# A change to a kernel

A Trainium2 kernel in raw Bass for eight cores. Each change is traced through the code before it is run; then its result is given, and at the end why.

## The inputs

From the reference program:

~~~python
D_MODEL = 1024
BATCH = 1
SEQ = 16384
DEPTH = 1
DEC_BATCH = 2
DEC_SEQ = 8192
PAST_LEN = 128
N_GROUPS = 3
WINDOWS = (128, 512, 2048)
DILATIONS = (1, 4, 16)
HEADS_PER_GROUP = 8
HEAD_DIM = 64
ATTN_WIDTH = HEADS_PER_GROUP * HEAD_DIM
QKV_WIDTH = N_GROUPS * ATTN_WIDTH
CONV_WIDTH = 512
CONV_K = 3
N_BRANCH = 2
IN_WIDTH = 3 * QKV_WIDTH + ATTN_WIDTH + 4 * CONV_WIDTH + N_BRANCH * D_MODEL
RMS_EPS = 1e-6
NEG_BIG = -1e30
kernel_name = "hybrid_dilated_attn_shortconv_encoder"
def setup_inputs(seed: int = 0) -> dict:
    key = jax.random.key(seed)
    ks = jax.random.split(key, 10)
    f32 = jnp.float32
    x_prompt = jax.random.normal(ks[0], (BATCH, SEQ, D_MODEL), f32)
    x_sample = jax.random.normal(ks[1], (DEC_BATCH, DEC_SEQ, D_MODEL), f32)
    norm_g = 1.0 + 0.02 * jax.random.normal(ks[2], (DEPTH, D_MODEL), f32)
    w_in = jax.random.normal(ks[3], (DEPTH, D_MODEL, IN_WIDTH), f32) * D_MODEL ** -0.5
    b_gate = 0.01 * jax.random.normal(ks[4], (DEPTH, N_BRANCH * D_MODEL), f32)
    conv_w = jax.random.normal(ks[5], (DEPTH, CONV_K, CONV_WIDTH), f32) * CONV_K ** -0.5
    w_attn_out = jax.random.normal(ks[6], (DEPTH, ATTN_WIDTH, D_MODEL), f32) * ATTN_WIDTH ** -0.5
    w_conv_out = jax.random.normal(ks[7], (DEPTH, CONV_WIDTH, D_MODEL), f32) * CONV_WIDTH ** -0.5
    w_o = jax.random.normal(ks[8], (DEPTH, D_MODEL, D_MODEL), f32) * D_MODEL ** -0.5
    final_g = 1.0 + 0.02 * jax.random.normal(ks[9], (D_MODEL,), f32)
    return {"x_prompt": x_prompt, "x_sample": x_sample, "norm_g": norm_g, "w_in": w_in,
            "b_gate": b_gate, "conv_w": conv_w, "w_attn_out": w_attn_out,
            "w_conv_out": w_conv_out, "w_o": w_o, "final_g": final_g}
~~~

## The kernel

This version passes the check below. Parts that the changes do not touch are left out, as marked.

~~~python
import contextlib
import numpy as np
import ml_dtypes
import concourse.bass as bass
import concourse.mybir as mybir
from concourse.bass_utils import run_bass_kernel_spmd
F32 = mybir.dt.float32
BF16 = mybir.dt.bfloat16
AF = mybir.ActivationFunctionType
ALU = mybir.AluOpType
NCORES = 8
D = 1024
INW = 9216
TOK_CORE = 4096
NOWN = 2048
XROWS = 6144
OWN0 = 1024
EPS = 1e-6
DIL = (1, 4, 16)
KTN = (17, 20, 32)
KOV = (1, 4, 16)
VB_T = 192
NT = XROWS // 128
WT = XROWS
X_BYTES = 84224
C_Q, C_K, C_V, C_ZA, C_HC, C_GB, C_GC, C_ZB, C_G = 0, 1536, 3072, 4608, 5120, 5632, 6144, 6656, 7168
CF_HB, CF_CW, CF_FL, CF_BG, CF_MH = 0, 16, 28, 32, 48
# ... lines 28 to 35 left out
    for t, base in enumerate((-64, 64)):
# ... lines 37 to 49 left out
class View:
    def __init__(self, ap2d):
        self.t = ap2d.tensor
        self.off = ap2d.offset
        self.ps = ap2d.ap[0][0]
        self.base = ap2d
    def ap(self, col, dims, p0=0, npart=128):
        return bass.AP(self.t, self.off + p0 * self.ps + col, [[self.ps, npart]] + [list(d) for d in dims])
    def cols(self, c0, n, p0=0, npart=128):
        return self.ap(c0, [[1, n]], p0, npart)
# ... lines 60 to 62 left out
        self.total, self.sent, self.at = 0, 0, {}
        self.h = None
    def plan(self, key):
        self.total += self.step
        self.at[key] = self.total
    def done(self, ins, key):
        self.sent += self.step
        assert self.at[key] == self.sent, (self.name, key)
        ins.then_inc(self.h, self.step)
# ... lines 72 to 75 left out
    def wait_ge(self, sig, value):
        if value <= self.met.get(sig.name, 0):
            return
        self.met[sig.name] = value
        if self.held is not None:
            self.e.wait_ge(*self.held)
        self.held = (sig.h, value)
    def do(self, ins):
        if self.held is not None:
            ins._wait_ge(*self.held)
            self.held = None
        return ins
# ... lines 88 to 92 left out
    def keep(self, ins):
        self.do(ins).then_inc(self.own.h, 1)
        self.n += 1
    def wait_kept(self):
        self.wait_ge(self.own, self.n)
TILES = [8, 9, 10, 11, 7] + list(range(12, 41)) + list(range(0, 7)) + list(range(41, 48))
UNITS = [(hp, h, g) for hp in range(4) for h in range(2) for g in (2, 1, 0)]
# ... lines 100 to 102 left out
NPE = 9
# ... lines 104 to 113 left out
def block_of(u, what):
    hp, h, g = UNITS[u]
    return (hp * 2 + h) * 10 + (9 if what == "za" else 3 * (2 - g) + "qkv".index(what))
# ... lines 117 to 158 left out
    return out
# ... lines 160 to 176 stand in the diff
    def ahead(n):
        while issued[0] < min(taken[0] + n, len(WBLOCKS)):
            out.append(("w", issued[0]))
            issued[0] += 1
    def take(u):
        taken[0] += 4 if UNITS[u][2] == 0 else 3
# ... lines 183 to 233 stand in the diff
        out.append(("out", i, b0))
        mm[0] += 1
        if i:
# ... lines 237 to 248 stand in the diff
    out.append(("fin", 31))
    return out
STAGE_A, STAGE_B, STAGE_C = stage_a(), stage_b(), stage_c()
def x_slot(i):
    return i if i < 8 else 8 + i % 6
class Signals:
    def __init__(self):
        self.made = []
        def S(name, step=1):
            self.made.append(Signal(name, step))
            return self.made[-1]
        self.tr = S("s_tr")
        self.cp = S("s_convproj")
        self.pj = S("s_proj")
        self.sc = S("s_scores")
        self.ov = S("s_values")
        self.gt = S("s_gateproj")
        self.br = S("s_branch")
# ... lines 267 to 270 left out
        self.sz = S("s_silu")
# ... lines 272 to 278 stand in the diff
        self.sq2 = S("s_square_out")
        self.cst = S("s_consts")
        self.nm = S("s_norm")
# ... lines 282 to 284 left out
        self.ed = S("s_edge_dve")
# ... lines 286 to 291 stand in the diff
        self.gst = S("s_ga")
        self.sg = S("s_gated")
        self.mg = S("s_merged")
# ... lines 295 to 304 left out
        self.d_kl, self.d_vl, self.d_ks, self.d_vs = many("d_kl", 2), many("d_vl", 2), many("d_ks", 3), many("d_vs", 3)
        self.d_gst = many("d_gst", 2)
        self.d_la, self.d_lc = many("d_la", 2), many("d_lc", 2)
        self.d_wao, self.d_wco, self.d_gx, self.d_wo = S("d_wao", 16), S("d_wco", 16), many("d_gx", 8), many("d_wo", 8)
        self.d_x3, self.d_y = many("d_x3", 4), many("d_y", 4)
        self.count()
    def count(self):
        self.hT = {}
        self.conv_use, self.piece_use, self.merge_use = [], [], []
        self.step_of = {}
        self.last_piece = {}
        for st in STAGE_A + STAGE_B + STAGE_C:
            kind, a = st[0], st[1:]
            if kind == "load":
                self.d_xa[x_slot(a[0])].plan(a[0])
# ... lines 320 to 372 left out
            elif kind == "ustart":
# ... lines 374 to 377 left out
                    self.d_vl[u % 2].plan(u)
# ... lines 379 to 385 stand in the diff
                g = UNITS[a[0]][2]
                self.d_ks[g].plan(a[0])
                self.d_vs[g].plan(a[0])
            elif kind == "s":
                self.sc.plan(a)
                for hh in range(2):
                    self.ex.plan(a + (hh,))
# ... lines 393 to 415 stand in the diff
                self.d_la[a[0] % 2].plan(a[0])
                self.d_lc[a[0] % 2].plan(a[0])
# ... lines 418 to 428 stand in the diff
                self.d_x3[a[0] % 4].plan(a[0])
# ... lines 430 to 438 left out
        self.fin_no = {key: n for n, key in enumerate(self.gst.at)}
        self.av_no = {key: n for n, key in enumerate(self.ov.at)}
        self.av_keys = list(self.ov.at)
        self.s_no = {key: n for n, key in enumerate(self.sc.at)}
        self.s_keys = list(self.sc.at)
        self.piece_no = {key: n for n, key in enumerate(self.piece_use)}
        self.conv_no = {key: n for n, key in enumerate(self.conv_use)}
        self.merge_no = {key: n for n, key in enumerate(self.merge_use)}
        self.fin_keys = list(self.gst.at)
    def conv_read(self, use):
# ... lines 449 to 460 stand in the diff
def build_program():
# ... lines 462 to 477 left out
    S = Signals()
    with contextlib.ExitStack() as es:
        def sb(name, shape, dt):
            return es.enter_context(nc.sbuf_tensor(name, shape, dt))
        hnT_t = sb("hnT", [128, 8 * WT], BF16)
# ... lines 483 to 492 left out
        hnT, wbf, etv, cf, stat = View(hnT_t[:]), View(wbf_t[:]), View(et_t[:]), View(cf_t[:]), View(stat_t[:])
        patc, patt, ident = View(cbf_t[:, 0:128]), View(patt_t[:]), View(cbf_t[:, 128:256])
        def xb(boff, nbytes, dt):
            a = X_t[:, boff // 2:(boff + nbytes) // 2]
            return View(a.bitcast(F32) if dt == F32 else a)
        def bank(b, nb=1):
            return View(ps_t[:, 512 * b:512 * (b + nb)])
# ... lines 500 to 513 left out
        qt_ = [xb(24576 * i, 4096, BF16) for i in range(2)]
        kt_ = [xb(24576 * i + 4096, 8192, BF16) for i in range(2)]
# ... lines 516 to 536 stand in the diff
            return ct, c, a0, (513 - a0 if c == 7 else 512 - a0)
        def tiles_of(g, quad, bi):
# ... lines 539 to 545 left out
        def spread(g, dst, c, per):
            if g == 0:
                return dst.ap(512 * c, [[1, 512]]), [[1, 512]]
            if g == 1:
# ... lines 550 to 562 stand in the diff
            for st in STAGE_A + STAGE_B + STAGE_C:
                kind, a = st[0], st[1:]
                if kind == "load":
                    i = a[0]
                    if i >= 14:
                        sp.wait_ge(S.nm, S.nm.at[i - 6])
# ... lines 569 to 592 left out
                elif kind == "ustart":
                    u = a[0]
                    hp, h, g = UNITS[u]
                    if h:
# ... lines 597 to 601 left out
                        if u >= 2:
                            sp.wait_ge(S.ov, S.ov.at[u - 2, 7])
                        S.d_vl[u % 2].done(sp.start().dma_start(out=vb_[u % 2].cols(0, KOV[g] * VB_T), in_=v_d[g].ap()), u)
                elif kind == "save":
                    u = a[0]
                    hp, h, g = UNITS[u]
                    t0 = KTN[g] - KOV[g]
                    klast, vlast = unit_ready(u)
                    sp.wait_ge(S.qk, S.qk.at[klast])
                    if hp:
# ... lines 612 to 622 stand in the diff
                    sp.wait_ge(S.gst, S.gst.at[a])
# ... lines 624 to 626 left out
                elif kind == "cw2":
                    sp.wait_ge(S.mk, S.mk.total)
# ... lines 629 to 673 left out
        def gpsimd_program(e):
# ... lines 675 to 688 left out
            for st in STAGE_A + STAGE_B + STAGE_C:
# ... lines 690 to 699 left out
                elif kind == "w":
                    b = a[0]
                    if b < 8:
                        po.wait_ge(S.cp, S.cp.at[S.step_of[b // 4, 7], "edge"])
                    else:
                        po.wait_ge(S.pj, S.pj.at[S.last_piece[b - 8]])
                    weights(S.d_w[b % 8], b, wbf.cols((b % 8) * 1024, 1024), WBLOCKS[b])
                elif kind == "cw1":
                    po.wait_ge(S.ov, S.ov.at[LAST_U - 1, 7])
                    S.d_wao.done(po.start().dma_start(out=wao.ap(0, [[D, 4], [1, D]]),
# ... lines 710 to 720 stand in the diff
                                                             in_=bass.AP(w_o, dt * 128 * D, [[D, 128], [1, D]])), 0)
        def tensor_program(e):
            pe = Lane(e)
            def wait_tokens(t0, n):
                for t in range(t0 // 128, (t0 + n - 1) // 128 + 1):
                    pe.wait_ge(*S.hT[t])
            def project(bk, w, t0, n, c0=0):
                for kt in range(8):
                    ins = pe.do(e.matmul(bank(bk).cols(c0, n), lhsT=w.cols(kt * 128, 128), rhs=hnT.cols(kt * WT + t0, n),
                                         start=(kt == 0), stop=(kt == 7)))
                return ins
            def conv_bank(use):
                n = S.conv_no[use]
                if n >= 6:
                    sig, v = S.conv_read(S.conv_use[n - 6])
                    pe.wait_ge(sig, v)
# ... lines 737 to 744 stand in the diff
                n = S.merge_no[use]
                b = n % 6
                if n >= 6:
                    sig, v = S.merge_read(S.merge_use[n - 6])
                elif b in PB_LAST:
                    sig, v = PB_LAST[b]
                else:
                    sig, v = S.ex, S.ex.total
                pe.wait_ge(sig, v)
                return b
            def piece_weights(b):
                pe.wait_ge(S.d_w[b % 8], S.d_w[b % 8].at[b])
                return View(wbf_t[:, (b % 8) * 1024:(b % 8 + 1) * 1024])
# ... lines 758 to 779 left out
            for st in STAGE_A:
# ... lines 781 to 792 left out
                elif kind == "edge" or kind == "conv2" and a[0] >= 3:
# ... lines 794 to 797 left out
                    if c in (0, 7):
# ... lines 799 to 801 left out
                        project(b, conv_weights(ct, "hc"), tok, 1, 0)
# ... lines 803 to 809 stand in the diff
                    hp, h, g = UNITS[u]
                    if kind == "q":
                        t0, n = OWN0 + NOWN * h + 512 * a[1], 512
                    else:
                        t0, n = k_start(g, h) + a[1], a[2]
                    wait_tokens(t0, n)
# ... lines 816 to 832 left out
                elif kind == "s":
                    u, i = a
                    hp, h, g = UNITS[u]
                    quad, j = divmod(i, 2)
                    n = S.s_no[a]
                    if i == 0:
                        klast, vlast = unit_ready(u)
# ... lines 840 to 856 stand in the diff
                    S.sc.done(ins, a)
                elif kind == "av":
                    u, i = a
                    hp, h, g = UNITS[u]
                    quad, j = divmod(i, 2)
                    n = S.av_no[a]
# ... lines 863 to 906 stand in the diff
                    m = c % 2
                    w, src = ((wao, GA_[m]), (wco, GC_[m]))[j]
                    pe.wait_ge(*((S.d_wao, 16), (S.d_wco, 16))[j])
                    sig = (S.d_la, S.d_lc)[j][m]
                    pe.wait_ge(sig, sig.at[c])
# ... lines 912 to 916 left out
                elif kind == "out":
# ... lines 918 to 920 left out
                    pe.wait_ge(S.mg, S.mg.at[c, 7])
                    if b0 == 6:
                        if i >= 1:
# ... lines 924 to 929 stand in the diff
                    for nh in range(2):
                        for dt in range(8):
# ... lines 932 to 938 stand in the diff
            ac = Lane(e, S.act_own)
            nstat = [0]
# ... lines 941 to 944 left out
            def copy(out, in_):
                return ac.do(e.activation(out=out, in_=in_, func=AF.Copy))
            for st in STAGE_A:
# ... lines 948 to 962 left out
                elif kind == "conv1":
# ... lines 964 to 973 left out
                    ac.wait_ge(S.cp, S.cp.at[k, "zb"])
                    S.sz.done(ac.do(e.activation(out=sz.base, in_=bank(bz).cols(0, 512), func=AF.Silu)), k)
                elif kind == "conv2":
                    k = a[0]
                    hcs = hcs_[k % 2]
                    if CONV[k][1] in (0, 7):
                        be = (S.conv_no[k, "edge"] + 1) % 6
# ... lines 981 to 993 stand in the diff
                        if kind == "k" and not h2:
                            ac.wait_ge(S.d_ks[g2], S.d_ks[g2].at[u - 2])
                    elif u == 0:
                        ac.wait_ge(S.nm, S.nm.total)
                    else:
                        ac.wait_ge(S.gcs, S.gcs.total)
                    ac.wait_ge(S.pj, S.pj.at[st])
# ... lines 1001 to 1004 left out
# ... lines 1005 to 1034 stand in the diff
                        ac.wait_ge(S.gst, S.gst.at[S.fin_keys[S.fin_no[a] - 2]])
# ... lines 1036 to 1055 stand in the diff
                    if i >= 1:
                        ac.wait_ge(S.sq2, S.sq2.at[i - 1])
                    ac.wait_ge(S.xs, S.xs.at[i])
                    square_sum(x3_[i % 4].base, junk.base, S.sq2, i)
        def vector_program(e):
# ... lines 1061 to 1067 left out
            for st in STAGE_A:
# ... lines 1069 to 1100 left out
                elif kind == "conv2":
# ... lines 1102 to 1129 left out
                    S.gcs.done(dv.do(e.tensor_tensor(out=gcs.cols(0, n), in0=cav, in1=GZ.cols(a0, n), op=ALU.mult)), k)
                    if c < 7:
# ... lines 1132 to 1138 stand in the diff
                    hp, h, g = UNITS[u]
                    nload = KOV[g] if h else 0
                    nt, nov = KTN[g], KOV[g]
                    if u >= 2:
                        dv.wait_ge(S.ov, S.ov.at[u - 2, 7])
                        hp2, h2, g2 = UNITS[u - 2]
                        if not h2:
                            dv.wait_ge(S.d_vs[g2], S.d_vs[g2].at[u - 2])
                    elif u == 0:
                        dv.wait_ge(S.nm, S.nm.total)
# ... lines 1149 to 1151 left out
                    dv.wait_ge(S.cst, S.cst.at["patt"])
# ... lines 1153 to 1168 stand in the diff
                        dv.wait_ge(S.ex, S.ex.at[a + (hh,)])
# ... lines 1170 to 1206 stand in the diff
                                            in1=rsc.cols(0, 512, 64, 64), op=ALU.mult))
                    dv.wait_ge(S.thz, S.thz.at[a])
                    if n >= 2:
                        dv.wait_ge(S.d_gst[k], S.d_gst[k].at[S.fin_keys[n - 2]])
# ... lines 1211 to 1222 stand in the diff
                    S.sg.done(dv.do(e.scalar_tensor_tensor(out=t.base, in0=t.base, scalar=1.0, in1=bank(b).cols(0, 512),
# ... lines 1224 to 1234 stand in the diff
                    dv.wait_ge(S.d_x3[i % 4], S.d_x3[i % 4].at[i])
# ... lines 1236 to 1285 left out
    for (sid, t0, S) in lay:
# ... lines 1287 to 1304 left out
~~~

## The check

Each version is built for the chip and then run in the instruction-level simulator with its race detector on. The run must end, and the outputs must be finite and agree with the reference within bounds. A version can fail by a data race, a semaphore race, a deadlock, NaN or inf, wrong values, a read of memory that it has not written, or a refusal by the build. The simulator fills memory that was never written with NaN and refuses most reads of bytes that still belong to an earlier tile.

## Change 1, to the kernel above

~~~diff
--- before.py
+++ after.py
@@ -160,17 +160,21 @@
 def pieces(u):
     hp, h, g = UNITS[u]
     nload = KOV[g] if h else 0
-    out = [("ustart", u)] + [("q", u, c) for c in range(4)]
+    out = [("q", u, c) for c in range(4)]
     if g == 0:
         out += [("k", u, 128 * h + 512 * c, 512) for c in range(4)]
         if not h:
             out.append(("k", u, 2048, 128))
     else:
         out += [("k", u, 512 * c, 512) for c in range(nload // 4, KTN[g] // 4)]
-    out += [("v", u, t0, min(4, KTN[g] - t0)) for t0 in range(nload, KTN[g], 4)]
-    if not h:
-        out.append(("save", u))
-    return out
+    return out + [("v", u, t0, min(4, KTN[g] - t0)) for t0 in range(nload, KTN[g], 4)]
+def start_unit(u):
+    return [("ustart", u)], [] if UNITS[u][1] else [("save", u)]
+LEAD = 4
+def shares(u, n):
+    first = 6 if u > 0 and UNITS[u - 1][2] == 0 else (n + 3) // 4
+    rest = n - first
+    return [first] + [rest * (b + 1) // 3 - rest * b // 3 for b in range(3)]
 def stage_b():
     out = []
     taken, issued = [0], [4]
@@ -183,51 +187,51 @@
     ahead(4)
     take(0)
     out.append(("etab", 0))
-    out.extend(pieces(0))
-    fin, late = [], []
+    begin, end = start_unit(0)
+    out.extend(begin + pieces(0) + end)
     for u, (hp, h, g) in enumerate(UNITS):
         last = u + 1 == len(UNITS)
         if h == 1 and g == 2 and hp < 3:
             out.append(("etab", hp + 1))
+        if u + 3 == len(UNITS):
+            out.append(("cw3",))
         if last:
-            ahead(7)
-            nxt = []
+            ahead(8)
+            out += [("cw1",), ("chunk", 0)]
+            begin, work, end = [], [("gate", 0, dt, j) for dt in range(LEAD) for j in range(2)], []
         else:
             ahead(4)
             take(u + 1)
-            nxt = pieces(u + 1)
-        def values(i, u=u, g=g):
-            out.append(("av", u, i))
-            if g == 0 and i % 2 == 1:
-                fin.append(("fin1", u, i // 2))
-                fin.append(("fin2", u, i // 2))
-        done = 0
-        for i in range(8):
-            out.append(("s", u, i))
+            begin, end = start_unit(u + 1)
+            work = pieces(u + 1)
+        n = shares(u, len(work))
+        for b in range(4):
+            mine, work = work[:n[b]], work[n[b]:]
+            if b == 3:
+                mine += end
+            if g == 0:
+                mine.append(("za", u, b))
+            fin = (u, b - 1) if g == 0 and b else (u - 1, 3) if g == 2 and u and not b else None
+            out.append(("s", u, 2 * b))
+            if fin and not b:
+                out += [("den",) + fin, ("rec",) + fin + (0,), ("rec",) + fin + (1,)]
+            out.append(("s", u, 2 * b + 1))
             if fin:
-                out.append(fin.pop(0))
-            if i == 0 and late:
-                late.pop()()
-                if last:
-                    out += [("cw1",), ("chunk", 0)]
-            if g == 2:
-                if i == 2:
-                    values(0)
-                    values(1)
-                elif i > 2:
-                    values(i - 1)
-            elif i >= 1:
-                values(i - 1)
-            upto = len(nxt) * (i + 1) // 8
-            out += nxt[done:upto]
-            done = upto
-        late.append(lambda values=values: values(7))
-    late.pop()()
-    out += fin
-    ahead(8)
+                out += [("muls",) + fin] if not b else [("den",) + fin, ("rec",) + fin + (0,)]
+            if b == 1:
+                out += begin
+            out += mine[:-1] + [("av", u, 2 * b)]
+            if fin and b:
+                out.append(("rec",) + fin + (1,))
+            out += mine[-1:] + [("av", u, 2 * b + 1)]
+            if g == 0:
+                out.append(("thz", u, b))
+            if fin and b:
+                out.append(("muls",) + fin)
     return out
 def stage_c():
-    out = [("cw2",), ("chunk", 1), ("x3", 0), ("x3", 1)]
+    last = len(UNITS) - 1
+    out = [("den", last, 3), ("rec", last, 3, 0)]
     mm = [0]
     def tick(b0):
         i = mm[0]
@@ -237,12 +241,18 @@
             out.append(("fin", i - 1))
         if i + 2 < 32:
             out.append(("x3", i + 2))
-    for c in range(8):
-        for dt in range(8):
-            out += [("gate", c, dt, 0), ("gate", c, dt, 1), ("br", c, dt, 0), ("br", c, dt, 1), ("merge", c, dt)]
-            if c > 0 and dt % 2 == 1:
-                tick(6)
-        if c + 2 < 8:
+    for n in range(64):
+        c, dt = divmod(n, 8)
+        out += [("br", c, dt, 0), ("br", c, dt, 1), ("merge", c, dt)]
+        if n == 0:
+            out.append(("rec", last, 3, 1))
+        if n == 1:
+            out += [("muls", last, 3), ("cw2",), ("chunk", 1), ("x3", 0), ("x3", 1)]
+        if n + LEAD < 64:
+            out += [("gate",) + divmod(n + LEAD, 8) + (j,) for j in range(2)]
+        if c > 0 and dt % 2 == 1:
+            tick(6)
+        if dt == 7 and c + 2 < 8:
             out.append(("chunk", c + 2))
     for k in range(4):
         tick((6, 0, 2, 4)[k])
@@ -272,7 +282,7 @@
         self.ea = S("s_edge_act")
         self.qk = S("s_qk")
         self.ex = S("s_exp")
-        self.oa = S("s_acc_act")
+        self.va = S("s_v_act")
         self.dn = S("s_den")
         self.th = S("s_tanh_za")
         self.tg = S("s_tanh_gate")
@@ -286,6 +296,7 @@
         self.gcs = S("s_gcs")
         self.one = S("s_ones")
         self.vb = S("s_v")
+        self.rec = S("s_reciprocal")
         self.mk = S("s_masked")
         self.oacc = S("s_acc_dve")
         self.thz = S("s_silu_za")
@@ -379,7 +390,7 @@
                 self.one.plan(u)
             elif kind in ("q", "k", "v"):
                 self.pj.plan(st)
-                (self.vb if kind == "v" else self.qk).plan(st)
+                self.piece_signal(st).plan(st)
                 self.piece_use.append(st)
                 self.last_piece[block_of(a[0], kind)] = st
             elif kind == "save":
@@ -393,23 +404,29 @@
                     self.mk.plan(a + (hh,))
             elif kind == "av":
                 self.ov.plan(a)
-                (self.oa if UNITS[a[0]][2] == 2 else self.oacc).plan(a)
-            elif kind == "fin1":
+                self.oacc.plan(a)
+            elif kind == "za":
+                self.pj.plan(st)
+                self.piece_use.append(st)
+                self.last_piece[block_of(a[0], "za")] = st
+                self.th.plan(a)
+            elif kind == "thz":
+                self.thz.plan(a)
+            elif kind == "den":
                 self.dn.plan(a)
-                self.pj.plan(("za",) + a)
-                self.piece_use.append(("za",) + a)
-                self.last_piece[block_of(a[0], "za")] = ("za",) + a
-                self.th.plan(a)
-                self.thz.plan(a)
-            elif kind == "fin2":
+            elif kind == "rec":
+                self.rec.plan(a)
+            elif kind == "muls":
                 self.gst.plan(a)
                 self.d_gst[(len(self.gst.at) - 1) % 2].plan(a)
             elif kind == "cw1":
                 self.d_wao.plan(0)
                 self.d_wco.plan(0)
+            elif kind == "cw3":
+                for i in range(8):
+                    self.d_gx[i].plan(0)
             elif kind == "cw2":
                 for i in range(8):
-                    self.d_gx[i].plan(0)
                     self.d_wo[i].plan(0)
                 self.d_fg.plan(0)
             elif kind == "chunk":
@@ -418,11 +435,11 @@
             elif kind == "gate":
                 self.gt.plan(a)
                 self.tg.plan(a)
-                self.merge_use.append(("gate",) + a)
+                (self.piece_use if 8 * a[0] + a[1] < LEAD else self.merge_use).append(st)
             elif kind == "br":
                 self.br.plan(a)
                 self.sg.plan(a)
-                self.merge_use.append(("br",) + a)
+                self.merge_use.append(st)
             elif kind == "merge":
                 self.mg.plan(a)
             elif kind == "x3":
@@ -449,12 +466,17 @@
         k, what = use
         sig = {"hc": self.hc, "gc": self.u, "zb": self.sz, "gb": self.gz, "edge": self.ed}[what]
         return sig, sig.at[k]
+    def piece_signal(self, use):
+        if use[0] == "v":
+            return self.va if UNITS[use[1]][2] == 2 else self.vb
+        return self.qk
     def piece_read(self, use):
-        if use[0] == "v":
-            return self.vb, self.vb.at[use]
         if use[0] == "za":
             return self.thz, self.thz.at[use[1:]]
-        return self.qk, self.qk.at[use]
+        if use[0] == "gate":
+            return self.tg, self.tg.at[use[1:]]
+        sig = self.piece_signal(use)
+        return sig, sig.at[use]
     def merge_read(self, use):
         sig = self.tg if use[0] == "gate" else self.sg
         return sig, sig.at[use[1:]]
@@ -516,21 +538,22 @@
         vb_ = [xb(24576 * i + 12288, 12288, BF16) for i in range(2)]
         vb32_ = [xb(24576 * i + 12288, 12288, F32) for i in range(2)]
         acc = xb(49152, 16384, F32)
-        pr_ = [xb(65536 + 2048 * i, 2048, BF16) for i in range(3)]
+        pr_ = [xb(65536 + 2048 * i, 2048, BF16) for i in range(3)] + [xb(81920, 2048, BF16)]
         rsc_ = [xb(71680 + 2048 * i, 2048, F32) for i in range(2)]
         th_ = [xb(75776 + 2048 * i, 2048, F32) for i in range(2)]
         gst_ = [xb(79872 + 1024 * i, 1024, BF16) for i in range(2)]
         wao, wco = xb(0, 8192, BF16), xb(8192, 8192, BF16)
         GA_ = [xb(16384, 4096, BF16), xb(40960, 4096, BF16)]
         GC_ = [xb(20480, 4096, BF16), xb(45056, 4096, BF16)]
-        gx_ = [xb(24576 + 2048 * i, 2048, BF16) for i in range(8)]
+        gx_ = [View(hnT_t[:, kt * WT:kt * WT + 1024]) for kt in range(8)]
         wo_ = [xb(49152 + 2048 * i, 2048, BF16) for i in range(8)]
         x3_ = [xb(65536 + 4096 * i, 4096, F32) for i in range(4)]
-        tga_ = [View(hnT_t[:, kt * WT + 5120:kt * WT + 6144].bitcast(F32)) for kt in (0, 1)]
-        tgc_ = [View(hnT_t[:, kt * WT + 5120:kt * WT + 6144].bitcast(F32)) for kt in (2, 3)]
+        tg_ = [View(hnT_t[:, kt * WT + 5120:kt * WT + 6144].bitcast(F32)) for kt in range(8)]
         fgV = View(et_t[:, 0:2048].bitcast(F32))
         def mrg(m, dt):
-            return hnT.cols(dt * WT + m * 512, 512)
+            return xb(24576 + (8 * m + dt) * 1024, 1024, BF16).base
+        def tg(c, dt, j):
+            return tg_[(2 * (8 * c + dt) + j) % 8]
         def conv_cols(k):
             ct, c = CONV[k]
             a0 = 1 if c == 0 else 0
@@ -550,13 +573,12 @@
                 return dst.ap(128 * c, [[512, 4], [1, 128]]) if per else dst.ap(512 * c, [[128, 4], [1, 128]]), [[1, 4], [4, 128]]
             return dst.ap(2048 * (c // 4) + 32 * (c % 4), [[128, 16], [1, 32]]), [[1, 16], [16, 32]]
         def unit_ready(u):
-            p = [x for x in pieces(u) if x[0] in "qkv"]
+            p = pieces(u)
             return [x for x in p if x[0] != "v"][-1], [x for x in p if x[0] == "v"][-1]
-        def scores_bank(n):
-            return 2
         SA_LAST = {b: S.conv_read([u for n, u in enumerate(S.conv_use) if (n + 1) % 6 == b][-1]) for b in range(6)}
-        PB_RING = (1, 4, 5, 0)
-        PB_LAST = {b: S.piece_read([u for n, u in enumerate(S.piece_use) if PB_RING[n % 4] == b][-1]) for b in PB_RING}
+        SA_LAST[6], SA_LAST[7] = S.hT[TILES[NPE - 1]], S.hT[TILES[NPE - 2]]
+        PB_RING = (0, 1, 7)
+        PB_LAST = {b: S.piece_read([u for n, u in enumerate(S.piece_use) if PB_RING[n % 3] == b][-1]) for b in PB_RING}
         LAST_U = len(UNITS) - 1
         def sync_program(e):
             sp = Lane(e)
@@ -612,11 +634,11 @@
                         sp.wait_ge(S.d_kl[(u - 3) % 2], S.d_kl[(u - 3) % 2].at[u - 3])
                     S.d_ks[g].done(sp.start().dma_start(out=k_d[g].ap(), in_=kt_[u % 2].cols(t0 * 128, KOV[g] * 128)), u)
                     sp.wait_ge(S.one, S.one.at[u])
-                    sp.wait_ge(S.vb, S.vb.at[vlast])
+                    sp.wait_ge(*S.piece_read(vlast))
                     if hp:
                         sp.wait_ge(S.d_vl[(u - 3) % 2], S.d_vl[(u - 3) % 2].at[u - 3])
                     S.d_vs[g].done(sp.start().dma_start(out=v_d[g].ap(), in_=vb_[u % 2].cols(t0 * VB_T, KOV[g] * VB_T)), u)
-                elif kind == "fin2":
+                elif kind == "muls":
                     u, cc = a
                     hp, h, g = UNITS[u]
                     k = S.fin_no[a] % 2
@@ -710,11 +732,12 @@
                                                       in_=bass.AP(w_ao, 0, [[D, 128], [128 * D, 4], [1, D]])), 0)
                     S.d_wco.done(po.start().dma_start(out=wco.ap(0, [[D, 4], [1, D]]),
                                                       in_=bass.AP(w_co, 0, [[D, 128], [128 * D, 4], [1, D]])), 0)
-                elif kind == "cw2":
-                    po.wait_ge(S.ov, S.ov.total)
+                elif kind == "cw3":
+                    po.wait_ge(S.pj, S.pj.at[unit_ready(LAST_U - 3)[1]])
                     for i in range(8):
                         dt, j = 4 + i // 2, i % 2
                         weights(S.d_gx[i], 0, gx_[i].base, C_G + 1024 * j + dt * 128)
+                elif kind == "cw2":
                     po.wait_ge(S.gst, S.gst.total)
                     for dt in range(8):
                         S.d_wo[dt].done(po.start().dma_start(out=wo_[dt].base,
@@ -737,8 +760,8 @@
                 return (n + 1) % 6
             def piece_bank(use):
                 n = S.piece_no[use]
-                b = PB_RING[n % 4]
-                sig, v = S.piece_read(S.piece_use[n - 4]) if n >= 4 else SA_LAST[b]
+                b = PB_RING[n % 3]
+                sig, v = S.piece_read(S.piece_use[n - 3]) if n >= 3 else SA_LAST[b]
                 pe.wait_ge(sig, v)
                 return b
             def merge_bank(use):
@@ -803,7 +826,7 @@
                         S.cp.done(project(b, conv_weights(ct, "gc"), tok, 1, 1), (k, "edge"))
                 elif kind == "conv1" and a[0] >= 3:
                     convolution(a[0], ROLES[:3])
-            for st in STAGE_B:
+            for st in STAGE_B + STAGE_C:
                 kind, a = st[0], st[1:]
                 if kind in ("q", "k"):
                     u = a[0]
@@ -840,17 +863,18 @@
                         pe.wait_ge(S.qk, S.qk.at[klast])
                         if h:
                             pe.wait_ge(S.d_kl[u % 2], S.d_kl[u % 2].at[u])
-                    if n >= 1:
-                        pe.wait_ge(S.ex, S.ex.at[S.s_keys[n - 1] + (1,)])
+                    b0 = 2 + 2 * (n % 2)
+                    if n >= 2:
+                        pe.wait_ge(S.ex, S.ex.at[S.s_keys[n - 2] + (1,)])
                     else:
-                        for b in (2, 3):
+                        for b in (b0, b0 + 1):
                             pe.wait_ge(*SA_LAST[b])
                     for b2 in range(2):
                         bi = 2 * j + b2
                         for t, tk in enumerate(tiles_of(g, quad, bi)):
                             for hh in range(2):
                                 ins = pe.do(e.matmul(
-                                    bank(2 + hh).cols(b2 * 256 + t * 128, 128),
+                                    bank(b0 + hh).cols(b2 * 256 + t * 128, 128),
                                     lhsT=kt_[u % 2].cols(tk * 128, 128, 64 * hh, 64),
                                     rhs=qt_[u % 2].cols((quad * 4 + bi) * 128, 128, 64 * hh, 64),
                                     start=True, stop=True))
@@ -863,44 +887,36 @@
                     if i == 0:
                         klast, vlast = unit_ready(u)
                         pe.wait_ge(S.one, S.one.at[u])
-                        pe.wait_ge(S.vb, S.vb.at[vlast])
+                        pe.wait_ge(*S.piece_read(vlast))
                         if h:
                             pe.wait_ge(S.d_vl[u % 2], S.d_vl[u % 2].at[u])
-                    if n >= 2:
-                        key = S.av_keys[n - 2]
-                        sig = S.oa if UNITS[key[0]][2] == 2 else S.oacc
-                        pe.wait_ge(sig, sig.at[key])
-                    else:
-                        pe.wait_ge(*S.hT[TILES[NPE - 2 + n]])
+                    pe.wait_ge(*((S.oacc, S.oacc.at[S.av_keys[n - 1]]) if n else SA_LAST[6]))
                     pe.wait_ge(S.mk, S.mk.at[u, i, 1])
-                    prv = pr_[S.s_no[a] % 3]
+                    prv = pr_[S.s_no[a] % 4]
                     for hh in range(2):
                         for b2 in range(2):
                             for t, tk in enumerate(tiles_of(g, quad, 2 * j + b2)):
                                 ins = pe.do(e.matmul(
-                                    bank(6 + n % 2).cols(hh * 256 + b2 * 128, 128),
+                                    bank(6).cols(hh * 256 + b2 * 128, 128),
                                     lhsT=vb_[u % 2].cols(tk * VB_T + 64 * hh, 128),
                                     rhs=prv.cols(hh * 512 + b2 * 256 + t * 128, 128),
                                     start=(t == 0), stop=(t == 1)))
                     S.ov.done(ins, a)
-                elif kind == "fin1":
+                elif kind == "za":
                     u, cc = a
                     hp, h, g = UNITS[u]
                     w = piece_weights(block_of(u, "za"))
-                    b = piece_bank(("za",) + a)
-                    S.pj.done(project(b, w, OWN0 + NOWN * h + 512 * cc, 512), ("za",) + a)
-            for st in STAGE_C:
-                kind, a = st[0], st[1:]
-                if kind == "gate":
+                    b = piece_bank(st)
+                    S.pj.done(project(b, w, OWN0 + NOWN * h + 512 * cc, 512), st)
+                elif kind == "gate":
                     c, dt, j = a
                     if dt < 4:
-                        b = 80 + 2 * dt + j
-                        w = piece_weights(b)
+                        w = piece_weights(80 + 2 * dt + j)
                     else:
                         i = 2 * (dt - 4) + j
                         pe.wait_ge(S.d_gx[i], 16)
                         w = gx_[i]
-                    bk = merge_bank(st)
+                    bk = piece_bank(st) if 8 * c + dt < LEAD else merge_bank(st)
                     S.gt.done(project(bk, w, OWN0 + 512 * c, 512), a)
                 elif kind == "br":
                     c, dt, j = a
@@ -924,6 +940,7 @@
                             pe.wait_ge(S.xs, S.xs.at[i - 1])
                         else:
                             pe.wait_ge(S.oacc, S.oacc.total)
+                            pe.wait_ge(*PB_LAST[7])
                     else:
                         pe.wait_ge(S.sg, S.sg.total)
                         pe.wait_ge(S.tg, S.tg.total)
@@ -932,7 +949,7 @@
                             if i == 0 and nh == 0:
                                 pe.wait_ge(S.d_wo[dt], 16)
                             ins = pe.do(e.matmul(bank(b0 + nh).cols(0, 512),
-                                                 lhsT=hnT.cols(dt * WT + m * 512 + r * 128, 128),
+                                                 lhsT=xb(24576 + (8 * m + dt) * 1024, 1024, BF16).cols(r * 128, 128),
                                                  rhs=wo_[dt].cols(nh * 512, 512), start=(dt == 0), stop=(dt == 7)))
                         S.wo.done(ins, (i, nh))
         def scalar_program(e):
@@ -981,13 +998,13 @@
                         ac.wait_ge(S.u, S.u.at[k])
                         ac.wait_ge(S.cp, S.cp.at[k, "edge"])
                         S.ea.done(copy(hcs.cols(0, 1), bank(be).cols(0, 1)), k)
-            for st in STAGE_B:
+            for st in STAGE_B + STAGE_C:
                 kind, a = st[0], st[1:]
                 if kind in ("q", "k"):
                     u = a[0]
                     hp, h, g = UNITS[u]
                     par = u % 2
-                    b = PB_RING[S.piece_no[st] % 4]
+                    b = PB_RING[S.piece_no[st] % 3]
                     if u >= 2:
                         ac.wait_ge(S.sc, S.sc.at[u - 2, 7])
                         hp2, h2, g2 = UNITS[u - 2]
@@ -1005,30 +1022,34 @@
                     else:
                         out, dims = spread(g, kt_[par], a[1] // 512, False)
                     S.qk.done(copy(out, bank(b).ap(0, dims)), st)
+                elif kind == "v" and UNITS[a[0]][2] == 2:
+                    u, t0, n = a
+                    b = PB_RING[S.piece_no[st] % 3]
+                    if u >= 2:
+                        ac.wait_ge(S.ov, S.ov.at[u - 2, 7])
+                        hp2, h2, g2 = UNITS[u - 2]
+                        if not h2:
+                            ac.wait_ge(S.d_vs[g2], S.d_vs[g2].at[u - 2])
+                    else:
+                        ac.wait_ge(S.nm, S.nm.total)
+                    ac.wait_ge(S.pj, S.pj.at[st])
+                    S.va.done(copy(vb_[u % 2].ap(t0 * VB_T, [[VB_T, n], [128, 2], [1, 64]]),
+                                   bank(b).ap(0, [[128, n], [64, 2], [1, 64]])), st)
                 elif kind == "s":
                     u, i = a
                     n = S.s_no[a]
-                    prv = pr_[n % 3]
-                    if n >= 3:
-                        ac.wait_ge(S.ov, S.ov.at[S.s_keys[n - 3]])
+                    prv = pr_[n % 4]
+                    if n >= 4:
+                        ac.wait_ge(S.ov, S.ov.at[S.s_keys[n - 4]])
                     else:
                         ac.wait_ge(S.gcs, S.gcs.total)
                         for k in range(2):
                             ac.wait_ge(S.d_gcs[k], S.d_gcs[k].total)
                     for hh in range(2):
                         ac.wait_ge(S.sc, S.sc.at[a])
-                        S.ex.done(ac.do(e.activation(out=prv.cols(hh * 512, 512), in_=bank(2 + hh).cols(0, 512),
+                        S.ex.done(ac.do(e.activation(out=prv.cols(hh * 512, 512), in_=bank(2 + 2 * (n % 2) + hh).cols(0, 512),
                                                      func=AF.Exp, scale=0.125)), a + (hh,))
-                elif kind == "av" and UNITS[a[0]][2] == 2:
-                    u, i = a
-                    quad, j = divmod(i, 2)
-                    n = S.av_no[a]
-                    if u >= 3:
-                        ac.wait_ge(S.gst, S.gst.at[u - 1, 3])
-                    ac.wait_ge(S.ov, S.ov.at[a])
-                    S.oa.done(copy(acc.ap(4 * quad + 2 * j, [[NOWN, 2], [1, 2], [16, 128]]),
-                                   bank(6 + n % 2).ap(0, [[256, 2], [128, 2], [1, 128]])), a)
-                elif kind == "fin1":
+                elif kind == "den":
                     u, cc = a
                     k = S.fin_no[a] % 2
                     if S.fin_no[a] >= 2:
@@ -1036,20 +1057,20 @@
                     ac.wait_ge(S.oacc, S.oacc.at[u, 2 * cc + 1])
                     ac.do(copy(rsc_[k].cols(0, 512, 0, 64), acc.cols(cc * 512, 512, 64, 64)))
                     S.dn.done(copy(rsc_[k].cols(0, 512, 64, 64), acc.cols(NOWN + cc * 512, 512, 0, 64)), a)
-                    b = PB_RING[S.piece_no[("za",) + a] % 4]
-                    ac.wait_ge(S.pj, S.pj.at[("za",) + a])
+                elif kind == "za":
+                    k = S.fin_no[a] % 2
+                    if S.fin_no[a] >= 2:
+                        ac.wait_ge(S.gst, S.gst.at[S.fin_keys[S.fin_no[a] - 2]])
+                    b = PB_RING[S.piece_no[st] % 3]
+                    ac.wait_ge(S.pj, S.pj.at[st])
                     S.th.done(ac.do(e.activation(out=th_[k].base, in_=bank(b).cols(0, 512), func=AF.Tanh, scale=0.5)), a)
-            for st in STAGE_C:
-                kind, a = st[0], st[1:]
-                if kind == "gate":
+                elif kind == "gate":
                     c, dt, j = a
-                    k = (8 * c + dt) % 2
-                    t = (tga_, tgc_)[j][k]
-                    if 8 * c + dt >= 2:
-                        ac.wait_ge(S.mg, S.mg.at[divmod(8 * c + dt - 2, 8)])
-                    b = S.merge_no[st] % 6
+                    if 8 * c + dt >= 4:
+                        ac.wait_ge(S.mg, S.mg.at[divmod(8 * c + dt - 4, 8)])
+                    b = PB_RING[S.piece_no[st] % 3] if st in S.piece_no else S.merge_no[st] % 6
                     ac.wait_ge(S.gt, S.gt.at[a])
-                    S.tg.done(ac.do(e.activation(out=t.base, in_=bank(b).cols(0, 512), func=AF.Tanh,
+                    S.tg.done(ac.do(e.activation(out=tg(c, dt, j).base, in_=bank(b).cols(0, 512), func=AF.Tanh,
                                                  bias=cf.cols(CF_HB + 8 * j + dt, 1), scale=0.5)), a)
                 elif kind == "out":
                     i = a[0]
@@ -1132,7 +1153,7 @@
                         dv.keep(e.tensor_copy(out=U.cols(0, 2), in_=U.cols(512, 2)))
                         dv.wait_ge(S.gcs, S.gcs.at[k])
                         dv.keep(e.tensor_copy(out=GZ.cols(0, 1), in_=GZ.cols(512, 1)))
-            for st in STAGE_B:
+            for st in STAGE_B + STAGE_C:
                 kind, a = st[0], st[1:]
                 if kind == "ustart":
                     u = a[0]
@@ -1153,16 +1174,21 @@
                     dv.wait_kept()
                     S.one.done(dv.do(e.tensor_copy(out=vb_[u % 2].ap(64 + VB_T * e0, [[VB_T, nov], [1, 64]]),
                                                    in_=patt.ap(64 * h, [[0, nov], [1, 64]]))), u)
-                elif kind == "v":
+                elif kind == "v" and UNITS[a[0]][2] != 2:
                     u, t0, n = a
-                    b = PB_RING[S.piece_no[st] % 4]
+                    b = PB_RING[S.piece_no[st] % 3]
+                    if u >= 2:
+                        dv.wait_ge(S.ov, S.ov.at[u - 2, 7])
+                        hp2, h2, g2 = UNITS[u - 2]
+                        if not h2:
+                            dv.wait_ge(S.d_vs[g2], S.d_vs[g2].at[u - 2])
                     dv.wait_ge(S.pj, S.pj.at[st])
                     S.vb.done(dv.do(e.tensor_copy(out=vb_[u % 2].ap(t0 * VB_T, [[VB_T, n], [128, 2], [1, 64]]),
                                                   in_=bank(b).ap(0, [[128, n], [64, 2], [1, 64]]))), st)
                 elif kind == "s":
                     u, i = a
                     hp, h, g = UNITS[u]
-                    prv = pr_[S.s_no[a] % 3]
+                    prv = pr_[S.s_no[a] % 4]
                     dv.wait_ge(S.d_e[hp % 2], S.d_e[hp % 2].at[hp, 2])
                     for hh in range(2):
                         p = prv.ap(hh * 512, [[256, 2], [1, 256]])
@@ -1170,37 +1196,42 @@
                         S.mk.done(dv.do(e.tensor_tensor(
                             out=p, in0=p, in1=etv.ap((hp % 2) * 1536 + (g * 2 + hh) * 256, [[0, 2], [1, 256]]),
                             op=ALU.mult)), a + (hh,))
-                elif kind == "av" and UNITS[a[0]][2] != 2:
+                elif kind == "av":
                     u, i = a
                     g = UNITS[u][2]
                     quad, j = divmod(i, 2)
                     n = S.av_no[a]
-                    if g == 1:
-                        out = acc.ap(quad + 1024 * j, [[NOWN, 2], [4, 256]])
-                        dv.wait_ge(S.oa, S.oa.at[u - 1, 7])
-                    else:
-                        out = acc.ap(512 * quad + 256 * j, [[NOWN, 2], [1, 256]])
+                    if i == 0 and u:
                         dv.wait_ge(S.oacc, S.oacc.at[u - 1, 7])
                     dv.wait_ge(S.ov, S.ov.at[a])
-                    S.oacc.done(dv.do(e.tensor_tensor(out=out, in0=bank(6 + n % 2).ap(0, [[256, 2], [1, 256]]), in1=out,
-                                                      op=ALU.add)), a)
-                elif kind == "fin1":
-                    u, cc = a
+                    if g == 2:
+                        S.oacc.done(dv.do(e.tensor_copy(out=acc.ap(4 * quad + 2 * j, [[NOWN, 2], [1, 2], [16, 128]]),
+                                                        in_=bank(6).ap(0, [[256, 2], [128, 2], [1, 128]]))), a)
+                    else:
+                        if g == 1:
+                            out = acc.ap(quad + 1024 * j, [[NOWN, 2], [4, 256]])
+                        else:
+                            out = acc.ap(512 * quad + 256 * j, [[NOWN, 2], [1, 256]])
+                        S.oacc.done(dv.do(e.tensor_tensor(out=out, in0=bank(6).ap(0, [[256, 2], [1, 256]]), in1=out,
+                                                          op=ALU.add)), a)
+                elif kind == "thz":
                     k = S.fin_no[a] % 2
-                    b = PB_RING[S.piece_no[("za",) + a] % 4]
-                    dv.wait_ge(S.dn, S.dn.at[a])
-                    dv.keep(e.reciprocal(out=rsc_[k].cols(0, 256), in_=rsc_[k].cols(0, 256)))
+                    b = PB_RING[S.piece_no[("za",) + a] % 3]
                     dv.wait_ge(S.th, S.th.at[a])
                     S.thz.done(dv.do(e.scalar_tensor_tensor(out=th_[k].base, in0=th_[k].base, scalar=1.0,
                                                             in1=bank(b).cols(0, 512), op0=ALU.add, op1=ALU.mult)), a)
-                elif kind == "fin2":
+                elif kind == "rec":
+                    u, cc, hf = a
+                    rsc = rsc_[S.fin_no[u, cc] % 2].cols(256 * hf, 256)
+                    dv.wait_ge(S.dn, S.dn.at[u, cc])
+                    S.rec.done(dv.do(e.reciprocal(out=rsc, in_=rsc)), a)
+                elif kind == "muls":
                     u, cc = a
                     n = S.fin_no[a]
                     k = n % 2
                     rsc, th = rsc_[k], th_[k]
-                    dv.keep(e.reciprocal(out=rsc.cols(256, 256), in_=rsc.cols(256, 256)))
                     dv.wait_ge(S.oacc, S.oacc.at[u, 2 * cc + 1])
-                    dv.wait_kept()
+                    dv.wait_ge(S.rec, S.rec.at[u, cc, 1])
                     dv.keep(e.tensor_tensor(out=rsc.cols(0, 512, 0, 64), in0=acc.cols(cc * 512, 512, 0, 64),
                                             in1=rsc.cols(0, 512, 0, 64), op=ALU.mult))
                     dv.keep(e.tensor_tensor(out=rsc.cols(0, 512, 64, 64), in0=acc.cols(NOWN + cc * 512, 512, 64, 64),
@@ -1211,12 +1242,9 @@
                     dv.wait_kept()
                     S.gst.done(dv.do(e.scalar_tensor_tensor(out=gst_[k].base, in0=rsc.base, scalar=0.5, in1=th.base,
                                                             op0=ALU.mult, op1=ALU.mult)), a)
-            nstat[0] = len(TILES)
-            for st in STAGE_C:
-                kind, a = st[0], st[1:]
-                if kind == "br":
+                elif kind == "br":
                     c, dt, j = a
-                    t = (tga_, tgc_)[j][(8 * c + dt) % 2]
+                    t = tg(c, dt, j)
                     b = S.merge_no[st] % 6
                     dv.wait_ge(S.tg, S.tg.at[a])
                     dv.wait_ge(S.br, S.br.at[a])
@@ -1224,11 +1252,13 @@
                                                            op0=ALU.add, op1=ALU.mult)), a)
                 elif kind == "merge":
                     c, dt = a
-                    k = (8 * c + dt) % 2
                     if c >= 2:
                         dv.wait_ge(S.wo, S.wo.at[4 * (c - 2) + 3, 1])
+                    else:
+                        dv.wait_ge(S.ov, S.ov.total)
                     dv.wait_ge(S.sg, S.sg.at[c, dt, 1])
-                    S.mg.done(dv.do(e.tensor_tensor(out=mrg(c % 2, dt), in0=tga_[k].base, in1=tgc_[k].base, op=ALU.add)), a)
+                    S.mg.done(dv.do(e.tensor_tensor(out=mrg(c % 2, dt), in0=tg(c, dt, 0).base, in1=tg(c, dt, 1).base,
+                                                    op=ALU.add)), a)
                 elif kind == "out":
                     i, b0 = a
                     x3 = x3_[i % 4]
~~~

### Trace

1. Hunks in order.
- `pieces`/`start_unit`/`shares`: unit start and save leave the piece list; `LEAD = 4`.
- `stage_b`: four blocks per unit, new events `za`, `thz`, `den`, `rec`, `muls`, `cw3`; gates 0..3 move into unit 23; the last unit calls `ahead(8)` instead of `ahead(7)`, and the closing `ahead(8)` goes.
- `stage_c`: leftover finish of (23,3), gates four ahead.
- Signals/`count`: `oa` out, `va` and `rec` in; early gates join `piece_use`.
- Buffers: fourth `pr_` at 81920; `gx_` into hnT columns 0..1023; eight `tg_`; `mrg` to X bytes 24576..40960.
- Banks: pieces on 0, 1, 7; scores on 2/3 and 4/5; values on 6.
- Sync, Pool, PE, ACT, DVE: matching rewrites; v pieces of g=2 go to ACT, all accumulation to DVE.

2. Banks. Score n uses b0 = 2 + 2*(n%2): n=0 takes 2,3; n=1 takes 4,5; n=2 waits `S.ex.at[S.s_keys[0] + (1,)]`. ACT reads `bank(2 + 2 * (n % 2) + hh)`. Value n on bank 6 waits `oacc` of n-1, and DVE is now its only reader. Pieces wait for the reader of piece n-3. Do the first users of 6 and 7 wait for the transposes' copies? `SA_LAST[6]` is TILES[8]=15 and `SA_LAST[7]` is TILES[7]=14. In any case q pieces 0 and 1 of unit 0 call `wait_tokens` over tiles 8..15 before bank 7 (piece 2) or 6 is touched. Closed.

3. Probabilities. `pr_[3]` spans 81920..83968, inside X_BYTES 84224 and past `gst_`, which ends at 81920. Exp n>=4 waits `ov` of n-4; within a unit, s(4) follows av(0) in the list. First use n=3 waits `gcs.total` and both `d_gcs`. Other tenants of those bytes are in left-out lines (junk among them), so nothing is claimed there.

4. Accumulator. Could g=2 of the next unit overwrite acc while the finish of (u-1,3) reads it? Block 0 of g=2 lists s0, den, rec, rec, s1, muls, then av 0. DVE's `muls` waits `rec`, hence `dn` from ACT, and its `dv.wait_kept()` covers both reads of acc before the final gst instruction. Then av 0 also waits `oacc` of (u-1,7). Columns inside one unit are disjoint. Closed.

5. Finish buffers. za(u,b) on ACT waits gst of finish number -2; muls(u,b-2) stands in block b-1, earlier in the list. `den` has the same wait. `rec` half 0 and half 1 count on one signal, and muls waits the second. No cycle.

6. v before ustart? In unit 0, shares(0,14) gives first=4, all q of unit 1, and `begin` opens block 1; so unit 1's v follow its ustart on DVE. ACT's v for unit 0 waits `nm.total`, later ones wait `ov` of u-2 and, where unit u-2 has h=0, `d_vs`. They write column groups 0..63 and 128..191 of each 192; the printed ustart write starts at 64, width 64. The preceding ustart fill is left out.

7. New homes. `gx_` covers tokens 0..1023. `cw3` waits `pj` of unit 20's last v, unit 20 being the last h=0 unit; gates and za start at OWN0=1024. `tg_` covers tokens 5120..6143; gate projections end at 5119, and unit 23's pieces are issued on PE before the gates, so `gt` follows them: the Trainium skill (TensorE page) states that matmuls start and complete in program order. `mrg` ends at 40960 where `GA_[1]` begins, and merges with c<2 wait `ov.total`. Closed.

8. Merge and output banks. br(0,0,0) takes bank 0 after `PB_LAST[0]`, the first gate there takes bank 2 after `ex.total`, and output on 6/7 waits `oacc.total` and `PB_LAST[7]`. Gate n waits `mg` of n-4, and gate n+4 is listed after merge n. Closed.

9. Weight ring. `taken` grows 3, 3, 4 per group, so 80 after take(23). At u=22 `ahead(4)` ran with taken 76, giving issued = 80. At u=23 `ahead(8)` issues blocks 80..87, all before the unit's events. Gate weights are `80 + 2 * dt + j`, so (0,3,1) needs block 87.

10. What does block 87 wait for on Pool? `po.wait_ge(S.pj, S.pj.at[S.last_piece[b - 8]])` names block 79. `block_of(23,"za")` = (3*2+1)*10+9 = 79, and `self.last_piece[block_of(a[0], "za")] = st` leaves ("za",23,3) there. Blocks 80..86 wait for 72..78, the v pieces of unit 21 and the q, k, v pieces of units 22 and 23, all issued before unit 23 begins; those pass.

11. Where does PE reach za(23,3) relative to gate (0,3,1)? `shares(23, 8)`: UNITS[22] has g=1, so first=(8+3)//4=2 and the rest are 2, 2, 2. Block 3: mine = gate(0,3,0), gate(0,3,1), then `mine.append(("za", u, b))`. `out += mine[:-1] + [("av", u, 2 * b)]` emits both gates and av(23,6); only then does `mine[-1:]` emit za(23,3).

12. Could the wait be met otherwise? PE at gate(0,3,1) executes `piece_weights(87)`, which waits `S.d_w[7].at[87]`. Only Pool's block-87 DMA raises d_w[7] to that value. Pool holds that DMA until `pj` reaches za(23,3), and `pj` is raised by PE's own pieces; gates raise `gt` and do not help. PE runs its stream in order, so za(23,3) never starts. The cycle is PE gate(0,3,1) → Pool block 87 → PE za(23,3). The old `ahead(7)` stopped at block 86 and issued 87 after the last finish steps, with gates only in stage C, so no such cycle existed there.

13. Consequences: Pool also never gets to `cw1`; ACT stops at that gate's `gt`, and DVE stops later for want of za(23,3) and values. This happens on every schedule, near the end of unit 23.

14. Weighing: banks, accumulator and moved buffers close on printed waits, and the unseen tenants remain only possibilities. The weight-ring cycle is certain. Forecast: the run stops in a deadlock at gate (0,3,1).

Verdict before the run: it deadlocks (chance of passing: 3 in 100).

### Result

The version deadlocked.

~~~text
DeadlockException: Deadlock detected!
simulate(): machine quiescent with 10 timeline(s) still parked — deadlock:
  Core 0: PE waits for PL, PL waits for PE.
  Core 0: PE is stuck at I-14677 (EventSemaphore, just before kernel.py:752): d_w7 (Sem164) is 176 and must be >= 192. PL I-16999 (DMACopy, kernel.py:700) would add 16, but comes 1 instruction after I-16998, where PL is stuck.
  Core 0: PL is stuck at I-16998 (EventSemaphore, just before kernel.py:700): s_proj (Sem102) is 367 and must be >= 368. PE I-14702 (Matmult, kernel.py:752) would add 1, but comes 25 instructions after I-14677, where PE is stuck.
  Core 0: DVE is stuck at I-3610 (TensorTensor, kernel.py:1215): s_values (Sem104) is 190 and must be >= 191. PE I-14694 (Matmult, kernel.py:899) would add 1, but comes 17 instructions after I-14677, where PE is stuck; 1 more instruction would add to it.
  Core 0: ACT is stuck at I-1900 (Activation, kernel.py:1073): s_gateproj (Sem105) is 7 and must be >= 8. PE I-14685 (Matmult, kernel.py:752) would add 1, but comes 8 instructions after I-14677, where PE is stuck; 120 more instructions would add to it.
  Core 0: SP is stuck at I-470 (EventSemaphore, just before kernel.py:646): s_ga (Sem
~~~

## Trying a fix

Steps 9 to 12 found this fault. Sem164, `d_w7`, at 176 short of 192 is PE in `piece_weights(87)`; `s_proj` at 367 short of 368 is Pool waiting for ("za",23,3), PE's own later projection. The SP line is cut. As long as that gate's block 87 reuses the slot of block 79, a repair must list that projection before gate (0,3,1).

~~~diff
--- before.py
+++ after.py
@@ -211,5 +211,5 @@
                 mine += end
             if g == 0:
-                mine.append(("za", u, b))
+                mine.insert(len(mine) - last, ("za", u, b))
             fin = (u, b - 1) if g == 0 and b else (u - 1, 3) if g == 2 and u and not b else None
             out.append(("s", u, 2 * b))
~~~

Unit 23 now lists gate, za, gate in each block, so block 87's wait is met before gate (0,3,1). Its piece three back is always an earlier block's reader or an earlier v piece, and `thz` of the previous block precedes the next za, so the three-bank ring closes. Other units keep their order and `count()` follows the list. Stage C has not yet run, so an unordered tenant in left-out lines remains the main risk; its printed waits all point backwards. Chance of passing: 84 in 100.

The patched version passed the check.

The run confirms the order: za(23,3) now precedes gate (0,3,1), and stage C, not reached before, ran to the end in the simulator, though not on a chip. This cures the cycle and keeps all eight early gates. It gives up the za's place after av(u, 2b) in all four blocks of unit 23, where only block 3 had to move. Moving gate (0,3,1) past the za is another place to mend.

## Why change 1 failed

The rule, from `po.wait_ge(S.pj, S.pj.at[S.last_piece[b - 8]])` and `piece_weights`: TensorE must list the last reader of block b-8 before the first reader of block b, since TensorE and Pool each run their own stream in order. Before the change, all gates stood in stage C, behind every za. The waits are real instructions, so a chip would hang too.

The trace in hindsight. Steps 9 to 12 decided it and hold, and their numbers recount. Step 13 is loose on DVE: the message stops it at `s_values` 190 of 191, the values of av(23,6), which stand before anything in its list that needs za(23,3). The first result also settles that blocks 80 to 86 pass, since PE stops only at the eighth gate. Step 7 assumed the key start of the h=1 units, which is left out, step 3 left unseen tenants open, and step 6 left open a fill that is not printed. The patched version keeps those buffer moves and passed in the simulator, which leaves the chip open.

To carry over. When a change issues a projection earlier while its weights sit in a ring, find which block last used the slot and check that this block's final reader comes before the projection in TensorE's own order, at the end of the schedule as well.
